# A change to a kernel

A Trainium2 kernel in Tile. Each change is traced through the code before it is run; then its result is given, and at the end why.

## The inputs

From the reference program:

~~~python
D_MODEL = 1024
BATCH = 1
SEQ = 1024
DEPTH = 1
DEC_BATCH = 8
DEC_SEQ = 4
PAST_LEN = 2048
PAGE_SIZE = 128
D_CONV = 512
CONV_WIDTH = 31
HEAD_DIM = 64
HEADS_PER_GROUP = 4
GROUPS = ((128, 1), (512, 4), (2048, 16))
N_ATT_HEADS = HEADS_PER_GROUP * len(GROUPS)
D_ATT = N_ATT_HEADS * HEAD_DIM
D_ATT_OUT = HEADS_PER_GROUP * HEAD_DIM
D_FF = ((8 * D_MODEL + 3 * 256 - 1) // (3 * 256)) * 256
D_PLE = 256
BLK = 128
N_IN = 2 * D_CONV + 3 * D_ATT + 2 * D_MODEL
EPS = 1e-6
NEG_INF = -1e30
kernel_name = "hybrid_conformer_dilated_attn_decode_step"
_first_inputs = setup_inputs
_narrow_inputs = setup_inputs
~~~

The reference program's inputs, by name, type and shape:

~~~text
x_prompt: float32 [1, 1024, 1024]
x_sample: float32 [8, 4, 1024]
state_conv: float32 [1, 8, 30, 512]
cache_kv_g0: float32 [1, 8, 128, 2, 4, 64]
cache_kv_g1: float32 [1, 8, 512, 2, 4, 64]
cache_kv_g2: float32 [1, 8, 2048, 2, 4, 64]
p_prompt: float32 [1, 1, 1024, 256]
p_sample: float32 [1, 8, 4, 256]
g_mix: float32 [1, 1024]
w_in: float32 [1, 1024, 5376]
w_dw: float32 [1, 31, 512]
b_dw: float32 [1, 512]
ln_g: float32 [1, 512]
ln_b: float32 [1, 512]
w_conv_out: float32 [1, 512, 1024]
w_att_out: float32 [1, 256, 1024]
w_out: float32 [1, 1024, 1024]
g_ffn: float32 [1, 1024]
w_ffn_gate: float32 [1, 1024, 2816]
w_ffn_up: float32 [1, 1024, 2816]
w_ffn_down: float32 [1, 2816, 1024]
g_ple: float32 [1, 1024]
w_ple_gate: float32 [1, 1024, 1024]
w_ple: float32 [1, 256, 1024]
g_final: float32 [1024]
~~~

## The kernel

This version passes the check below. Parts that the changes do not touch are left out, as marked.

~~~python
import math
from collections import deque
from contextlib import ExitStack
import concourse.bass as bass
import concourse.tile as tile
from concourse import mybir
from concourse._compat import with_exitstack
F32 = mybir.dt.float32
F32R = mybir.dt.float32r
I32 = mybir.dt.int32
AF = mybir.ActivationFunctionType
OP = mybir.AluOpType
AX = mybir.AxisListType.X
PSUM = bass.MemoryType.PSUM
DRAM = bass.MemoryType.DRAM
D = 1024
DC = 512
TP = 1024
T = 1056
NCH = 3
C = 352
CP = (352, 352, 320)
KD = 8
FT = 22
F_CHUNKS = (6, 6, 5, 5)
EPS = 1e-6
NEG = -1e30
DIL = (1, 4, 16)
NB = (8, 8, 8)
SOFF = (0, 132, 261, 390)
V_MIX, V_FFN, V_PLE, V_FIN, V_BDW, V_LNG, V_LNB, V_WDW = 0, 8, 16, 24, 32, 36, 40, 44
V_N = V_WDW + 4 * 31
PRIO = 300
Q = 264
NS = 2
KEPT = (2, 3, 4, 5, 6)
@with_exitstack
def hybrid_layer(ctx: ExitStack, tc: tile.TileContext, I, O):
    nc = tc.nc
    te, ve, ac, gp, sy = nc.tensor, nc.vector, nc.scalar, nc.gpsimd, nc.sync
    def pool(name, **kw):
        return tc.tile_pool(name=name, bufs=1, reuse_waits="tile", **kw)
    consts = ctx.enter_context(pool("consts"))
    dram = ctx.enter_context(tc.tile_pool(name="dram", bufs=1, space=DRAM))
    wp = ctx.enter_context(pool("w"))
    hs_ = ExitStack()
    hp = hs_.enter_context(pool("h"))
    psx = ctx.enter_context(tc.tile_pool(name="psx", bufs=2, space=PSUM, reuse_waits="tile"))
    ident = consts.tile([128, 128], F32, name="ident")
    ones = consts.tile([128, 128], F32, name="ones")
    vec = consts.tile([128, V_N], F32, name="vec")
    ve.memset(ones, 1.0)
    def vcol(i):
        return vec[:, i:i + 1]
# ... lines 55 to 59 left out
    for i in range(FT):
        order += [(I["w_fg"][i], 8, "pair"), (I["w_fu"][i], 8, "pair")]
    for fc, nf in enumerate(F_CHUNKS):
        order += [(I["w_fd"][fc, i, :, :nf], nf) for i in range(8)]
    order += [(I["w_pg"][i], 8) + ("kept",) * (i in KEPT) for i in range(8)]
    order += [(I["w_pg"][i], 8) for i in range(7) if i not in KEPT]
    order = deque(order)
    staged, ready = deque(), deque()
    keep = [None]
    last_act = [None]
    def stage():
        if order:
            src, n, *kind = order.popleft()
            st = wp.tile([128, 8, 128], F32, name="wst", tag="wst", bufs=2)
            sy.dma_start(st[:, :n, :], src)
            staged.append((st, n, *kind))
    def prepare():
        if staged and "pair" not in staged[0]:
            st, n, *kind = staged.popleft()
            p, b = (keep[0], len(KEPT)) if kind else (wp, 2)
            hi = p.tile([128, 8, 128], F32R, name="whi", tag="whi", bufs=b)
            lo = p.tile([128, 8, 128], F32R, name="wlo", tag="wlo", bufs=b)
            with tc.high_priority(offset=PRIO):
                last_act[0] = ac.activation(hi[:, :n, :], st[:, :n, :], AF.Copy)
                ve.tensor_tensor(lo[:, :n, :], st[:, :n, :], hi[:, :n, :].bitcast(F32), op=OP.subtract)
            ready.append((hi, lo))
            stage()
    def slab():
        if not ready:
            prepare()
        w = ready.popleft()
        prepare()
        return w
    def mm3(ps, w, ks, rhs):
        hi, lo = w
        n = len(ks)
        for i, (k, (rh, rl)) in enumerate(zip(ks, rhs)):
            te.matmul(ps, hi[:, k, :], rh, start=(i == 0), stop=False)
            te.matmul(ps, hi[:, k, :], rl, start=False, stop=False)
            te.matmul(ps, lo[:, k, :], rh, start=False, stop=(i == n - 1))
    STEPS = ("M1", "M5", "M6", "M3", "M7", "M2", "M4")
    def pair_parts(px, n_pairs):
        tags = ((wp, "whi"), (wp, "wlo"), (px, "wx"))
        count = [0]
        def part(x, k):
            p, tag = tags[count[0] % 3]
            count[0] += 1
            t = p.tile([128, 2, k, 128], F32R, name="wq", tag=tag, bufs=2)
            last_act[0] = ac.activation(t[:, 0], x, AF.Copy)
            ve.tensor_tensor(t[:, 1], x, t[:, 0].bitcast(F32), op=OP.subtract)
            return t
        def total(a, b, op, k):
            t = px.tile([128, k, 128], F32, name="ws", tag="ws", bufs=3)
            ve.tensor_tensor(t, a, b, op=op)
            return t
# ... lines 115 to 120 left out
            def s1_():
                sums[1] = total(a21, a22, OP.add, k)
                return part(sums[1], k)
            yield s1_
            def s2_():
                sums[2] = total(sums[1], a11, OP.subtract, k)
                return part(sums[2], k)
# ... lines 128 to 131 left out
            def last():
                t = part(a22, k)
                stage()
                stage()
                return t
            yield last
    class Parts:
        def __init__(self, px, n_pairs, ahead=5):
            self.it, self.ahead, self.made = pair_parts(px, n_pairs), ahead, deque()
        def make(self):
            with tc.high_priority(offset=PRIO):
                f = next(self.it, None)
                if f:
                    self.made.append(f())
        def next(self):
            while len(self.made) <= self.ahead:
                n = len(self.made)
                self.make()
                if len(self.made) == n:
                    break
            return self.made.popleft()
    def mm_part(ps, w, h, start, k):
        for i in range(k):
            te.matmul(ps, w[:, 0, i], h[:, 0, i], start=start and i == 0, stop=False, skip_group_check=True)
            te.matmul(ps, w[:, 0, i], h[:, 1, i], start=False, stop=False, skip_group_check=True)
            te.matmul(ps, w[:, 1, i], h[:, 0, i], start=False, stop=i == k - 1, skip_group_check=True)
    def split(hi, lo, x):
        ac.activation(hi, x, AF.Copy)
        ve.tensor_tensor(lo, x, hi.bitcast(F32), op=OP.subtract)
    def split_gain(hi, lo, x, g):
        ac.activation(hi, x, AF.Copy, scale=g)
        ve.scalar_tensor_tensor(lo, x, g, hi.bitcast(F32), op0=OP.mult, op1=OP.subtract)
    copies = deque()
    def pace(n=1):
        for _ in range(n):
            if copies and last_act[0] is not None:
                dst, src = copies.popleft()
                with tc.issue_after(last_act[0].ins):
                    ac.dma_start(dst, src)
    for nm, rows in (("kg1", 128), ("vg1", 128), ("kg2", 128), ("vg2", 128)):
        for q in range(4):
            copies.append((O["o_" + nm][32 * q:32 * q + 32], I[nm][32 * q:32 * q + 32, 1:, :]))
    for nm in ("kg0", "vg0"):
        copies.append((O["o_" + nm], I[nm][0:32, 4:, :]))
    for b in range(8):
        for q in range(4):
            copies.append((O["o_rest2"][b, 32 * q:32 * q + 32], I["rest2"][b, 32 * q:32 * q + 32]))
    bg, bga = deque(), deque()
    def pump(n, q=None):
        q = bg if q is None else q
        for _ in range(n):
            if q:
                q.popleft()()
    def misc():
        return psx.tile([128, 512], F32, name="misc", tag="misc")
    J3 = (0, 128, 224)
    def rstd_cols(p, sqs, n=float(D)):
        w = 3 * len(sqs)
        ps = misc()
        for i, sq in enumerate(sqs):
            sq = sq if isinstance(sq, list) else [sq]
            for j, o in enumerate(J3):
                for n_, s_ in enumerate(sq):
                    te.matmul(ps[:, 3 * i + j:3 * i + j + 1], s_[:, o:o + 128], ones[:, 0:1],
                              start=n_ == 0, stop=n_ == len(sq) - 1)
        t = p.tile([128, 3, 9], F32, name="nv", tag="nv", bufs=2)
# ... lines 198 to 200 left out
        ve.tensor_scalar(yi, v.bitcast(I32), 1, None, op0=OP.logical_shift_right)
# ... lines 202 to 207 left out
    def rstd_rows(cols, i=0):
        ps = misc()
        for j, o in enumerate(J3):
            te.transpose(ps[:, o:o + 128], cols[:, 3 * i + j:3 * i + j + 1].to_broadcast([128, 128]), ident)
        return ps[:, :C]
    def rstd(p, sq):
        return rstd_rows(rstd_cols(p, [sq]))
    def new_h():
        hi = hp.tile([128, KD, C], F32R, name="hhi", tag="hhi", bufs=3)
        lo = hp.tile([128, KD, C], F32R, name="hlo", tag="hlo", bufs=3)
        return hi, lo
    hT = [None] * NCH
    def pairs(t, n=KD):
        hi, lo = t
        return [(hi[:, k, :], lo[:, k, :]) for k in range(n)]
    ple_d = dram.tile([128, KD, T], F32, name="pled")
    gc_d = [dram.tile([128, T], F32, name=f"gcd{m}") for m in range(KD)]
    ga_d = [dram.tile([128, 2, T], F32, name=f"gad{m}") for m in range(KD)]
    x_d = [dram.tile([128, T], F32, name=f"xd{m}") for m in range(KD)]
    mid_d = [dram.tile([128, T], F32, name=f"midd{f}") for f in range(FT)]
    c_d = [dram.tile([128, 4, C], F32, name=f"cd{c}") for c in range(NCH)]
    scr = [dram.tile([3, 32, 256], F32, name=f"scr{g}") for g in range(3)]
    evs = ExitStack()
    ev = evs.enter_context(pool("ev"))
    def et_tile():
        return ev.tile([128, T], F32, name="et", tag="et", bufs=2)
    p1 = ExitStack()
    mm1 = p1.enter_context(tc.tile_pool(name="mm1", bufs=6, space=PSUM, reuse_waits="tile"))
    def mmtile(p):
        return p.tile([128, 512], F32, name="mm", tag="mm")
    p0 = ExitStack()
    xp = p0.enter_context(pool("x"))
    pin = xp.tile([128, NCH, 2, C], F32, name="pin")
    phl = xp.tile([128, 2, NCH, 2, C], F32R, name="phl")
# ... lines 242 to 244 left out
    for c in range(NCH):
        x = xp.tile([128, KD, C], F32, name="x", tag="x", bufs=3)
        xt.append(x)
    def load_x(c):
        for q in range(4):
            sy.dma_start(xt[c][:, 2 * q:2 * q + 2], I["x"][c, :, 2 * q:2 * q + 2])
    load_x(0)
    sy.dma_start(vec, I["vec"])
    sy.dma_start(ident, I["ident"])
    for c in range(1, NCH):
        sy.dma_start(pin[:, c], I["p"][c])
    stage()
    load_x(1)
    load_x(2)
    split(phl[:, 0, 0], phl[:, 1, 0], pin[:, 0])
    wple = slab()
    def squares(c):
        x = xt[c]
        sqs = []
        for q in range(4):
            sq = xp.tile([128, 2, C], F32, name="sq", tag="sq", bufs=8)
            ac.activation(sq, x[:, 2 * q:2 * q + 2], AF.Square)
            sqs.append(sq)
        if c == 0:
            for q in range(1, 4):
                ve.tensor_tensor(sqs[0], sqs[0], sqs[q], op=OP.add)
        else:
            gp.tensor_tensor(sqs[0], sqs[0], sqs[1], op=OP.add)
            ve.tensor_tensor(sqs[2], sqs[2], sqs[3], op=OP.add)
            ve.tensor_tensor(sqs[0], sqs[0], sqs[2], op=OP.add)
# ... lines 275 to 277 left out
    def scale(c, r):
        x = xt[c]
        hT[c] = hi, lo = new_h()
        for k in range(KD):
            ve.scalar_tensor_tensor(x[:, k], x[:, k], vcol(V_MIX + k), r, op0=OP.mult, op1=OP.mult)
            ac.activation(hi[:, k], x[:, k], AF.Copy)
            (gp if k % 2 else ve).tensor_tensor(lo[:, k], x[:, k], hi[:, k].bitcast(F32), op=OP.subtract)
    def ple_tiles(m0, w):
        ets = [xp.tile([128, T], F32, name="pe", tag="pe", bufs=5) for _ in range(4)]
        for c in range(NCH):
            for m in range(4):
                ps = mmtile(mm1)
                mm3(ps[:, :C], w, [2 * m, 2 * m + 1],
                    [(phl[:, 0, c, k], phl[:, 1, c, k]) for k in range(2)])
                ac.activation(ets[m][:, c * C:(c + 1) * C], ps[:, :C], AF.Copy)
        for m in range(4):
            sy.dma_start(ple_d[:, m0 + m], ets[m])
    with tc.high_priority(offset=PRIO):
        cols = [rstd_cols(xp, [squares(0)]), rstd_cols(xp, [squares(c) for c in (1, 2)])]
        scale(0, rstd_rows(cols[0]))
# ... lines 298 to 301 left out
    with tc.high_priority(offset=PRIO):
# ... lines 303 to 306 left out
    def proj(evac, psp):
        w = slab()
        for c in range(NCH):
            ps = mmtile(psp)
            mm3(ps[:, :C], w, range(KD), pairs(hT[c]))
            with tc.high_priority(offset=PRIO):
                evac(c, ps)
        if psp is mm1:
            pace(1)
    cv = ExitStack()
    up = cv.enter_context(pool("u"))
    acc = up.tile([128, 4, T], F32, name="acc")
    U = up.tile([128, 4, 30 + TP], F32, name="U")
    Us = up.tile([128, 4, 8, 34], F32, name="Us")
    win = up.tile([128, 32, 31], F32, name="win")
    ve.memset(U[:, :, 0:30], 0.0)
    sy.dma_start(Us, I["state"])
    def conv_ops(ct):
        w0 = V_WDW + 31 * ct
        def first():
            ve.tensor_scalar(acc[:, ct, :TP], U[:, ct, :TP], vcol(w0), vcol(V_BDW + ct),
                             op0=OP.mult, op1=OP.add)
        bg.append(first)
        def tap(j):
            def f():
                ve.scalar_tensor_tensor(acc[:, ct, :TP], U[:, ct, j:j + TP], vcol(w0 + j),
                                        acc[:, ct, :TP], op0=OP.mult, op1=OP.add)
            return f
        for j in range(1, 31):
            bg.append(tap(j))
        def samp():
            u = Us[:, ct]
            src = bass.AP(tensor=u.tensor, offset=u.offset, ap=[u.ap[0], [34, 8], [1, 4], [1, 31]])
            wv = vec[:, w0:w0 + 31]
            wb = wv[:, None, :].to_broadcast([128, 32, 31]).rearrange("p (b n) j -> p b n j", n=4)
            w4 = win.rearrange("p (b n) j -> p b n j", n=4)
            ve.tensor_tensor(w4, src, wb, op=OP.mult)
        def samp2():
            so = acc[:, ct, TP:].rearrange("p (n b) -> p b n", b=8)
            w4 = win.rearrange("p (b n) j -> p b n j", n=4)
            ve.tensor_reduce(so, w4, axis=AX, op=OP.add)
            ve.tensor_scalar(acc[:, ct, TP:], acc[:, ct, TP:], vcol(V_BDW + ct), None, op0=OP.add)
        bg.append(samp)
        bg.append(samp2)
    def layer_norm():
        s2s = []
        for c in range(NCH):
            a = acc[:, :, c * C:(c + 1) * C]
            t = up.tile([128, 2, C], F32, name="lt", tag="lt", bufs=2)
            ve.tensor_tensor(t, a[:, :2], a[:, 2:], op=OP.add)
            ve.tensor_tensor(t[:, 0], t[:, 0], t[:, 1], op=OP.add)
            ps = misc()
            te.matmul(ps[:, :C], ones, t[:, 0], start=True, stop=True)
            s2 = up.tile([128, C], F32, name="ls", tag="ls", bufs=3)
            for k in range(4):
# ... lines 362 to 364 left out
                else:
                    q = up.tile([128, C], F32, name="lq", tag="lq", bufs=2)
                    ac.activation(q, a[:, k], AF.Square)
                    ve.tensor_tensor(s2, s2, q, op=OP.add)
            s2s.append(s2)
        cols = rstd_cols(up, s2s, float(DC))
        for c in range(NCH):
# ... lines 372 to 377 left out
    for ct in range(4):
        sig = et_tile()
        proj(lambda c, ps: ac.activation(sig[:, c * C:(c + 1) * C], ps[:, :C], AF.Sigmoid), mm1)
        def glu(c, ps):
            n = CP[c]
            ve.tensor_tensor(U[:, ct, 30 + c * C:30 + c * C + n], ps[:, :n], sig[:, c * C:c * C + n],
                             op=OP.mult)
            if n < C:
                ve.tensor_tensor(Us[:, ct, :, 30:34].rearrange("p b n -> p n b"),
                                 ps[:, n:C].rearrange("p (n b) -> p n b", b=8),
                                 sig[:, TP:].rearrange("p (n b) -> p n b", b=8), op=OP.mult)
        proj(glu, mm1)
        conv_ops(ct)
    sy.dma_start(O["o_convp"], U[:, :, TP:TP + 30])
    sy.dma_start(O["o_convs"], Us)
    for dst in gc_d + [d[:, 0] for d in ga_d]:
        et = et_tile()
        proj(lambda c, ps: ac.activation(et[:, c * C:(c + 1) * C], ps[:, :C], AF.Sigmoid), mm1)
        sy.dma_start(dst, et)
    pump(1000)
    with tc.high_priority():
        layer_norm()
# ... lines 400 to 403 left out
    ohi = op_.tile([128, 2, T], F32R, name="ohi")
    olo = op_.tile([128, 2, T], F32R, name="olo")
    sp = os_.enter_context(pool("samp", side="right"))
    p2 = ExitStack()
    ap_ = p2.enter_context(pool("att"))
    psm = p2.enter_context(tc.tile_pool(name="mm2", bufs=2, space=PSUM, reuse_waits="tile"))
    pss = p2.enter_context(tc.tile_pool(name="ps_s", bufs=2, space=PSUM, reuse_waits="tile"))
    psn = p2.enter_context(tc.tile_pool(name="ps_n", bufs=1, space=PSUM, reuse_waits="tile"))
    ap_.tile([128, 3, 8, 2], F32, name="mcol", tag="mcol", bufs=2)
    for nm, sh, b in ([(f"vt{g}", [128, 8, 2, 65], 1) for g in range(3)] +
                      [("pt", [128, 512], 2), ("bcot", [128, 2, 512], 2), ("negm", [128, 3, 8, 2], 1),
                       ("rl", [128, 8], 2), ("S2", [128, 2, 1024], 1), ("S1", [128, 2, 1536], 1),
                       ("mrow", [2, TP], 1), ("bias", [128, 2, 256], 1)] +
                      [(nm, [128, T], 1) for nm in "qkv"] + [("S0", [128, 2, 1920], 1)]):
        ap_.tile(sh, F32, name=nm, tag=nm, bufs=b)
    CK = 8
    oacc = sp.tile([128, 3, 64], F32, name="oacc")
    sv = sp.tile([128, 8, 3], F32, name="sv")
    def sample_ops(g):
        n_new = 4 if g == 0 else 1
        nk = 128 + n_new
        st = {}
        def load():
            st["s"] = sp.tile([128, 132], F32, name="sc", tag="sc", bufs=1)
            st["b"] = sp.tile([128, 132], F32, name="sbias", tag="sbias", bufs=1)
            sy.dma_start(st["b"][:, :nk], I["sbias"][:, SOFF[g]:SOFF[g + 1]])
            st["q"] = a = sp.tile([128, 64], F32, name="sq", tag="sq", bufs=2)
            sy.dma_start(a, scr[g][0].rearrange("t (h d) -> (t h) d", d=64))
            for i, nm in ((1, "k"), (2, "v")):
                st[nm] = b = sp.tile([128, 4, 64], F32, name="sn" + nm, tag="sn" + nm, bufs=1)
                if g == 0:
                    for j in range(4):
                        sy.dma_start(b[32 * j:32 * j + 32],
                                     scr[g][i].rearrange("(n b) (h d) -> (b h) n d", n=4, d=64))
                else:
                    sy.dma_start(b[:, 0], scr[g][i].rearrange("t (h d) -> (t h) d", d=64))
        def k_part(kt, off, n):
            gp.tensor_tensor(kt, kt, st["q"][:, None, :].to_broadcast([128, n, 64]), op=OP.mult)
            ve.tensor_reduce(st["s"][:, off:off + n], kt, axis=AX, op=OP.add)
        def smax():
            s = st["s"][:, :nk]
            ve.tensor_tensor(s, s, st["b"][:, :nk], op=OP.add)
            ve.tensor_reduce(sv[:, 0, g:g + 1], s, axis=AX, op=OP.max)
            ve.tensor_scalar(sv[:, 1, g:g + 1], sv[:, 0, g:g + 1], -1.0, None, op0=OP.mult)
            ac.activation(s, s, AF.Exp, bias=sv[:, 1, g:g + 1], accum_out=sv[:, 2, g:g + 1])
        def v_part(vt, off, n):
            gp.tensor_tensor(vt, vt, st["s"][:, off:off + n, None].to_broadcast([128, n, 64]), op=OP.mult)
            if not st.get("o"):
                ve.tensor_reduce(oacc[:, g], vt.rearrange("p n d -> p d n"), axis=AX, op=OP.add)
                st["o"] = True
                return
            if n > 1:
                pr = sp.tile([128, 64], F32, name="pr", tag="pr", bufs=2)
                ve.tensor_reduce(pr, vt.rearrange("p n d -> p d n"), axis=AX, op=OP.add)
            else:
                pr = vt[:, 0]
            ve.tensor_tensor(oacc[:, g], oacc[:, g], pr, op=OP.add)
        def steps(nm, part):
            for i in range(0, 128, CK):
                def f(i=i):
                    kt = sp.tile([128, CK, 64], F32, name="kt", tag="kt", bufs=4)
                    sy.dma_start(kt, I[f"{nm}g{g}"][:, i:i + CK, :])
                    part(kt, i, CK)
                bg.append(f)
            bg.append(lambda: part(st[nm][:, :n_new], 128, n_new))
        bg.append(load)
        steps("k", k_part)
        bg.append(smax)
        steps("v", v_part)
    def sample_out():
        ve.tensor_reduce(sv[:, 3, 0:1], sv[:, 0], axis=AX, op=OP.max)
        ve.tensor_scalar(sv[:, 3, 1:2], sv[:, 3, 0:1], -1.0, None, op0=OP.mult)
        ac.activation(sv[:, 4], sv[:, 0], AF.Exp, bias=sv[:, 3, 1:2])
        ve.tensor_tensor(sv[:, 5], sv[:, 4], sv[:, 2], op=OP.mult)
        ve.tensor_reduce(sv[:, 6, 0:1], sv[:, 5], axis=AX, op=OP.add)
        ve.reciprocal(sv[:, 6, 1:2], sv[:, 6, 0:1])
        ve.tensor_scalar(sv[:, 7], sv[:, 4], sv[:, 6, 1:2], None, op0=OP.mult)
        ve.tensor_scalar(oacc[:, 0], oacc[:, 0], sv[:, 7, 0:1], None, op0=OP.mult)
        for g in (1, 2):
            ve.scalar_tensor_tensor(oacc[:, 0], oacc[:, g], sv[:, 7, g:g + 1], oacc[:, 0],
                                    op0=OP.mult, op1=OP.add)
        ps = misc()
        te.transpose(ps[:64, :128], oacc[:, 0], ident)
        so = sp.tile([128, 2, 32], F32, name="so")
        src = ps[:64, :128].rearrange("d (t h) -> d h t", h=4)
        for e in range(2):
            ve.tensor_copy(so[64 * e:64 * e + 64], src[:, e::2, :])
        split(ohi[:, :, TP:], olo[:, :, TP:], so)
    def group_view(t, g):
        return t[:, :TP].rearrange("p (r u) -> p u r", r=DIL[g])
    def evac_group(t, g, c, ps, i):
        d, n = DIL[g], CP[c]
        def cp(out, src):
            if i == 3:
                ve.tensor_copy(out, src)
            else:
                ac.activation(out, src, AF.Copy, scale=0.125 if i == 0 else 1.0)
        if d == 1:
            cp(t[:, c * C:(c + 1) * C], ps[:, :C])
            return
        u0, un = c * C // d, n // d
        cp(group_view(t, g)[:, u0:u0 + un, :], ps[:, :n].rearrange("p (u r) -> p u r", r=d))
        if n < C:
            cp(t[:, TP:], ps[:, n:C])
    def blocks(g):
        if g == 0:
            return [(128 * b, 128 * max(b - 1, 0), 256 if b else 128, 0 if b else 128) for b in range(8)]
        if g == 1:
            return [(256 * r + 128 * ub, 256 * r, 128 + 128 * ub, 128 - 128 * ub)
                    for r in range(4) for ub in range(2)]
        return [(128 * j, 128 * j, 128, 0) for j in range(8)]
    BL = [blocks(g) for g in range(3)]
    SW = [sum(b[2] for b in BL[g]) for g in range(3)]
    def softmax_ops(pair, S, VT, mcol):
        st = {}
        def rows(g, hf):
            def f():
                if "row" not in st:
                    st["row"] = ap_.tile([2, TP], F32, name="mrow", tag="mrow", bufs=1)
                mrow = st["row"]
                ps = misc()
                for b in range(4):
                    te.transpose(ps[0:2, 128 * b:128 * b + 128], mcol[:, g, 4 * hf + b, :], ident)
                if g == 0:
                    ve.tensor_copy(mrow[:, 512 * hf:512 * hf + 512], ps[0:2, :])
                    return
                d = DIL[g]
                nat = mrow.rearrange("e (u r) -> e u r", r=d)[:, :, d // 2 * hf:d // 2 * (hf + 1)]
                ve.tensor_tensor(nat, nat, ps[0:2, :].rearrange("e (r u) -> e u r", r=d // 2), op=OP.max)
            return f
        def back():
            mrow = st["row"]
            mrow2 = ap_.tile([128, 2, 512], F32, name="mrow2", tag="bcot", bufs=2)[0:2].rearrange(
                "e a b -> e (a b)")
            ve.tensor_copy(mrow2.rearrange("e (r u) -> e r u", r=16),
                           mrow.rearrange("e (u r) -> e r u", r=16))
            ps = misc()
            for g in range(3):
                for b in range(8):
                    if g == 0:
                        src = mrow[:, 128 * b:128 * b + 128]
                    elif g == 1:
                        r, ub = b // 2, b % 2
                        src = mrow.rearrange("e (u r) -> e r u", r=4)[:, r, 128 * ub:128 * ub + 128]
                    else:
                        src = mrow2[:, 128 * b:128 * b + 128]
                    i = 2 * (8 * g + b)
                    te.transpose(ps[:, i:i + 2], src, ident[0:2, 0:2])
            st["neg"] = ap_.tile([128, 3, 8, 2], F32, name="negm", tag="negm", bufs=1)
            ve.tensor_scalar(st["neg"].rearrange("p g b e -> p (g b e)"), ps[:, :48], -1.0, None,
                             op0=OP.mult)
        ops = [rows(g, hf) for g in range(3) for hf in range(2)] + [back]
        for e in range(2):
            hd = {}
            def begin(hd=hd):
                hd["N"] = [psn.tile([128, 512], F32, name=f"N{i}", tag=f"N{i}") for i in range(2)]
                hd["started"] = [False, False]
            def pv(hd, bank, out, vk, p):
                te.matmul(out, vk, p, start=not hd["started"][bank], stop=False, skip_group_check=True)
                hd["started"][bank] = True
# ... lines 564 to 570 left out
            def part_op(i0, e=e, hd=hd, todo=todo):
                def f():
                    if i0 == 0:
                        begin(hd)
                    part = todo[i0:i0 + 4]
                    Nb = hd["N"]
                    ps = pss.tile([128, 512], F32, name="ps_s", tag="ps_s")
                    for i, (g, b, kb, so, head, off, nk) in enumerate(part):
                        if head:
                            sb = S[g][:, e, off:off + nk]
                            ac.activation(sb, sb, AF.Exp, bias=st["neg"][:, g, b, e:e + 1])
                    for i, (g, b, kb, so, head, off, nk) in enumerate(part):
                        te.transpose(ps[:, 128 * i:128 * i + 128], S[g][:, e, so:so + 128], ident)
                    pt = ap_.tile([128, 512], F32, name="pt", tag="pt", bufs=2)
                    n = 128 * len(part)
                    if pair or (i0 // 4) % 2:
                        ac.activation(pt[:, :n], ps[:, :n], AF.Copy)
                    else:
                        ve.tensor_copy(pt[:, :n], ps[:, :n])
                    for i, (g, b, kb, so, head, off, nk) in enumerate(part):
                        p = pt[:, 128 * i:128 * i + 128]
                        vk = VT[g][:, kb, e, :]
                        if g == 0:
                            pv(hd, b // 4, Nb[b // 4][:65, 128 * (b % 4):128 * (b % 4) + 128], vk, p)
                        elif g == 1:
                            r, ub = b // 2, b % 2
                            pv(hd, ub, Nb[ub][:65].rearrange("p (u r) -> p r u", r=4)[:, r, :], vk, p)
                        else:
                            for hf in range(2):
                                pv(hd, hf,
                                   Nb[hf][:65].rearrange("p (u r) -> p r u", r=16)[:, 2 * b:2 * b + 2, :],
                                   vk, p.rearrange("k (r u) -> k r u", r=2)[:, :, 32 * hf:32 * hf + 32])
                return f
            ops += [part_op(i0) for i0 in range(0, len(todo), 4)]
            def recip(e=e, hd=hd):
                t = ap_.tile([128, 2, 512], F32, name="lrow", tag="bcot", bufs=2)
                ps = misc()
                for hf in range(2):
                    ac.activation(t[64:65, hf], hd["N"][hf][64:65, :], AF.Copy)
                for b in range(8):
                    te.transpose(ps[:, b:b + 1], t[64:65, b // 4, 128 * (b % 4):128 * (b % 4) + 128],
                                 ident[64:65, 64:65])
                hd["rl"] = ap_.tile([128, 8], F32, name="rl", tag="rl", bufs=2)
                ve.reciprocal(hd["rl"], ps[:, :8])
            def fin(hf, e=e, hd=hd):
                def f():
                    t = ap_.tile([128, 2, 512], F32, name="bcot", tag="bcot", bufs=2)
                    ps = misc()
                    for b in range(4):
                        te.transpose(ps[:64, 128 * b:128 * b + 128],
                                     hd["rl"][:, 4 * hf + b:4 * hf + b + 1].to_broadcast([128, 64]), ident)
                    ac.activation(t[:64, 0], ps[:64, :], AF.Copy)
                    h = slice(64 * e, 64 * e + 64)
                    ve.tensor_tensor(t[h, 1], hd["N"][hf][:64, :], t[:64, 0], op=OP.mult)
                    s = slice(512 * hf, 512 * hf + 512)
                    split(ohi[h, pair, s], olo[h, pair, s], t[h, 1])
                return f
            ops += [recip, fin(0), fin(1)]
        bga.extend(ops)
    for pair in range(2):
        S, VT = [], []
        mcol = ap_.tile([128, 3, 8, 2], F32, name="mcol", tag="mcol", bufs=2)
        for g in range(3):
            bt = ap_.tile([128, 2, 256 if g < 2 else 128], F32, name="bias", tag="bias", bufs=1)
            sy.dma_start(bt, I[f"bias{g}"][pair])
            qkv = []
            for i, nm in enumerate("qkv"):
                t = ap_.tile([128, T], F32, name=nm, tag=nm, bufs=1)
                qkv.append(t)
                proj(lambda c, ps: evac_group(t, g, c, ps, i), psm)
                if i == 1:
                    q, k = qkv
                    s = ap_.tile([128, 2, SW[g]], F32, name=f"S{g}", tag=f"S{g}", bufs=1)
                    S.append(s)
                    off = 0
                    for b0 in range(0, 8, 2):
                        pss2 = [pss.tile([128, 2, 256], F32, name="ps_s", tag="ps_s") for e in range(2)]
                        for b in (b0, b0 + 1):
                            q0, k0, nk, _ = BL[g][b]
                            for e in range(2):
                                h = slice(64 * e, 64 * e + 64)
                                te.matmul(pss2[e][:, b - b0, :nk], q[h, q0:q0 + 128], k[h, k0:k0 + nk],
                                          start=True, stop=True)
                        for b in (b0, b0 + 1):
                            q0, k0, nk, o = BL[g][b]
                            for e in range(2):
                                ve.tensor_tensor_reduce(out=s[:, e, off:off + nk], in0=pss2[e][:, b - b0, :nk],
                                                        in1=bt[:, e, o:o + nk], scale=1.0, scalar=-3e38,
                                                        op0=OP.add, op1=OP.max,
                                                        accum_out=mcol[:, g, b, e:e + 1])
                            off += nk
            v = qkv[2]
            for i, t in ((0, k), (1, v)):
                if g == 0:
                    sy.dma_start(O["o_p0"][i, pair], t[:, 896:1024])
                elif g == 1:
                    sy.dma_start(O["o_p1"][i, pair],
                                 t[:, :TP].rearrange("p (r u) -> p r u", r=4)[:, :, 128:])
                else:
                    sy.dma_start(O["o_p2"][i, pair], t[:, :TP])
            vt = ap_.tile([128, 8, 2, 65], F32, name=f"vt{g}", tag=f"vt{g}", bufs=1)
            VT.append(vt)
            ve.memset(vt[:, :, :, 64:65], 1.0)
            for b0 in range(0, 8, 4):
                ps = misc()
                for b in range(4):
                    te.transpose(ps[:, 128 * b:128 * b + 128],
                                 v[:, 128 * (b0 + b):128 * (b0 + b) + 128], ident)
                for e in range(2):
                    ac.activation(vt[:, b0:b0 + 4, e, :64],
                                  ps.rearrange("p (b e d) -> p b e d", b=4, e=2)[:, :, e, :], AF.Copy)
            ps = misc()
            for i in range(3):
                te.transpose(ps[0:32, 128 * i:128 * i + 128], qkv[i][:, TP:], ident)
            st = ap_.tile([32, 3, 128], F32, name="stok", tag="bcot", bufs=2)
            ac.activation(st, ps[0:32, :384].rearrange("p (i f) -> p i f", i=3), AF.Copy)
            sy.dma_start(scr[g][:, :, 128 * pair:128 * pair + 128].rearrange("i t f -> t i f"), st)
            sy.dma_start(O["o_new"][g, :, :, 128 * pair:128 * pair + 128].rearrange("i t f -> t i f"),
                         st[:, 1:, :])
        softmax_ops(pair, S, VT, mcol)
        pump(1000, bga)
    cT = []
    for c in range(NCH):
        hi, lo = new_h()
        for q in range(2):
            et = et_tile()
            e2 = et[:, :2 * C].rearrange("p (k t) -> p k t", k=2)
            sy.dma_start(e2, c_d[c][:, 2 * q:2 * q + 2])
            split(hi[:, 2 * q:2 * q + 2], lo[:, 2 * q:2 * q + 2], e2)
        cT.append((hi, lo))
    for m in range(KD):
        if m % 2 == 0:
            w = slab()
        et = et_tile()
        sy.dma_start(et, gc_d[m])
        for c in range(NCH):
            s = slice(c * C, (c + 1) * C)
            ps = mmtile(psm)
            mm3(ps[:, :C], w, range(4 * (m % 2), 4 * (m % 2) + 4), pairs(cT[c], 4))
            ve.tensor_tensor(et[:, s], ps[:, :C], et[:, s], op=OP.mult)
        sy.dma_start(ga_d[m][:, 1], et)
    for g in range(3):
        sample_ops(g)
    bg.append(sample_out)
    pump(len(bg))
    p2.close()
    evs.close()
    mm = ctx.enter_context(tc.tile_pool(name="mm3", bufs=6, space=PSUM, reuse_waits="tile"))
    ga_dma = [None]
    def ga_load(c, m):
        s = slice(c * C, (c + 1) * C)
        t = lp.tile([128, 2, C], F32, name="ga", tag="ga", bufs=6)
        ga_dma[0] = sy.dma_start(t, ga_d[m][:, :, s])
        return t
    sqa = [None] * NCH
    def cs_(c):
        return slice(c * C, (c + 1) * C)
    def accum_sq(p, c, m, end=False, at=None, into=None):
        x = x1[:, m if at is None else at, cs_(c)]
        if m == 0:
            sqa[c] = p.tile([128, C], F32, name="sqa", tag="sqa", bufs=3) if into is None else into
            ac.activation(sqa[c], x, AF.Square)
        else:
            t = p.tile([128, C], F32, name="sqt", tag="sqt", bufs=2)
            ac.activation(t, x, AF.Square)
            if end:
                sqa[c] = [sqa[c], t]
            else:
                ve.tensor_tensor(sqa[c], sqa[c], t, op=OP.add)
    def to_input(p, c, m, gain, into):
        accum_sq(p, c, m, into=into)
        hi, lo = hT[c]
        split_gain(hi[:, m], lo[:, m], x1[:, m, cs_(c)], vcol(gain + m))
    def norm_done(p, cs):
        cols = rstd_cols(p, [sqa[c] for c in cs])
        for i, c in enumerate(cs):
            ac.activation(rT[:, cs_(c)], rstd_rows(cols, i), AF.Copy)
    mix0 = ExitStack()
    lm = mix0.enter_context(pool("mix0"))
    mixes = [(lm.tile([128, KD, C], F32R, name="mh"), lm.tile([128, KD, C], F32R, name="ml")),
             new_h(), new_h()]
    late = ExitStack()
    lp = late.enter_context(pool("late"))
    ga_next = ga_load(0, 0)
    for m in range(KD):
        if m % 4 == 0:
            w = slab()
        for c in range(NCH):
            s = slice(c * C, (c + 1) * C)
            ga = ga_next if c + m == 0 else ga_load(c, m)
            ps = mmtile(mm)
            mm3(ps[:, :C], w, [2 * (m % 4), 2 * (m % 4) + 1],
                [(ohi[:, k, s], olo[:, k, s]) for k in range(2)])
            ve.tensor_tensor(ga[:, 0], ps[:, :C], ga[:, 0], op=OP.mult)
            gp.tensor_tensor(ga[:, 0], ga[:, 0], ga[:, 1], op=OP.add)
            split(mixes[c][0][:, m], mixes[c][1][:, m], ga[:, 0])
    os_.close()
    late.close()
    xp1 = ctx.enter_context(pool("x1", side="right"))
    x1 = xp1.tile([128, KD, T], F32, name="x1")
    rT = xp1.tile([128, T], F32, name="r")
# ... lines 772 to 774 left out
    KH = KD // 2
    B = {}
    def blk(s, k, t):
        o = (2 * s + t) * Q
        return x1[:, KH * k:KH * k + KH, o:o + Q]
    def put(j, s, x):
        split(B[j, s][:, 0], B[j, s][:, 1], x)
    def room(steps):
        for j in steps:
            for s in range(NS):
                B[j, s] = fh.tile([128, 2, KH, Q], F32R, name="hq", tag="hq", bufs=NS * len(steps))
    room(("M1", "M5"))
    def sets(m, t):
        return x1[:, m].rearrange("p (s t q) -> p s t q", s=NS, t=2)[:, :, t]
    lq = ExitStack()
    lp = lq.enter_context(pool("lateq"))
    def x_load(m):
        for c in (1, 2, 0):
            with tc.issue_after(ga_dma[0].ins):
                sy.dma_start(x1[:, m:m + 2, cs_(c)], I["x"][c, :, m:m + 2])
# ... lines 795 to 832 left out
        ve.tensor_tensor(blk(s, 1, 0), blk(s, 1, 0), blk(s, 0, 0), op=OP.subtract)
        put("M4", s, blk(s, 1, 0))
    for f in range(FT):
        X, V, Z, G, U = ({} for _ in range(5))
        for j in STEPS:
            w = parts.next()
            for s in range(NS):
# ... lines 840 to 848 left out
                if j == "M1":
                    G[s] = fe.tile([128, 2, Q], F32, name="fg", tag="fg", bufs=3)
                    ac.activation(G[s][:, 0], bank, AF.Copy)
                elif j == "M5":
                    U[s] = fe.tile([128, Q], F32, name="fu", tag="fu", bufs=3)
# ... lines 854 to 883 left out
    msts = [msp.tile([128, T], F32, name=f"mst{i}") for i in range(3)]
    fp = fs.enter_context(pool("ffn", side="right"))
    rooms = [fp.tile([128, 2, T], F32R, name=f"mid{i}") for i in range(max(F_CHUNKS) + 1)]
    nfc = len(F_CHUNKS)
    mids = deque()
    def mid_load(f):
        st, mid = msts[f % len(msts)], rooms[-1 - f % len(rooms)]
        sy.dma_start(st, mid_d[f])
        with tc.high_priority(offset=2 * PRIO):
            split(mid[:, 0], mid[:, 1], st)
        mids.append((mid[:, 0], mid[:, 1]))
# ... lines 895 to 915 left out
    def y_out(c, r):
        for k in range(0, KD, 2):
            y = lp2.tile([128, 2, C], F32, name="y", tag="y", bufs=4)
            (ve if c == 2 else gp).tensor_tensor(y, x1[:, k:k + 2, cs_(c)], r[:, None, :].to_broadcast([128, 2, C]),
                                                 op=OP.mult)
            (sy if k % 4 else ac).dma_start(O["o_y"][c, :, k:k + 2], y)
    pls = [None] * NCH
    wpg = [None] * KD
    for cs, ms in (((0, 1), range(KD)), ((2,), (7, 2, 3, 4, 5, 6, 0, 1))):
        for i, m in enumerate(ms):
# ... lines 926 to 928 left out
            for c in cs:
                s = slice(c * C, (c + 1) * C)
                pl = lp2.tile([128, C], F32, name="pl", tag="pl", bufs=6)
# ... lines 932 to 934 left out
                sg = lp2.tile([128, C], F32, name="sg", tag="sg", bufs=3)
# ... lines 936 to 948 left out
def _layout(inp):
# ... lines 950 to 952 left out
    out = {}
    def tok(xp, xs, kt):
        x = np.concatenate([xp[0], xs.transpose(1, 0, 2).reshape(32, -1)], axis=0)
        return np.ascontiguousarray(x.T.reshape(kt, 128, NCH, C).transpose(2, 1, 0, 3))
    out["x"] = tok(a["x_prompt"], a["x_sample"], 8)
    out["p"] = tok(a["p_prompt"][0], a["p_sample"][0], 2)
    def tiles(w):
        K, M = w.shape
        return np.ascontiguousarray(w.reshape(K // 128, 128, M // 128, 128).transpose(2, 1, 0, 3))
    def slabs(w):
        t = tiles(w)
        n = 8 // t.shape[2]
        return np.ascontiguousarray(
            t.reshape(t.shape[0] // n, n, 128, t.shape[2], 128).transpose(0, 2, 1, 3, 4)
            .reshape(t.shape[0] // n, 128, 8, 128))
# ... lines 968 to 972 left out
    for pair in range(2):
# ... lines 974 to 990 left out
    def cols(v):
        return v.reshape(-1, 128).T
# ... lines 993 to 996 left out
    st = np.zeros((128, 4, 8, 34), f)
# ... lines 998 to 1000 left out
    for i, nm in enumerate("kv"):
# ... lines 1002 to 1033 left out
_OUTS = {
# ... lines 1035 to 1053 left out
    def prompt(a, n):
        return a.reshape(2, 2, 2, 64, n).transpose(4, 0, 1, 2, 3).reshape(1, 1, n, 2, 4, 64)
# ... lines 1056 to 1058 left out
    new = r["o_new"].reshape(3, 2, 4, 8, 4, 64).transpose(0, 1, 3, 2, 4, 5)
# ... lines 1060 to 1063 left out
        both = []
# ... lines 1065 to 1067 left out
        res.append(np.stack(both, axis=3))
# ... lines 1069 to 1072 left out
def _program(shapes):
    import concourse.bacc as bacc
    nc = bacc.Bacc("TRN2", target_bir_lowering=False, num_devices=1)
    I = {k: nc.dram_tensor("in_" + k, s, F32, kind="ExternalInput").ap() for k, s in shapes.items()}
    O = {k: nc.dram_tensor(k, s, F32, kind="ExternalOutput").ap() for k, s in _OUTS.items()}
    with tile.TileContext(nc, schedule_with_timeline_sim=True) as tc:
        hybrid_layer(tc, I, O)
    return nc
def kernel(**inputs):
    from concourse.bass_utils import run_bass_kernel_spmd as _run
    arrays = _layout(inputs)
    nc = _program({k: v.shape for k, v in arrays.items()})
    r = _run(nc, [{"in_" + k: v for k, v in arrays.items()}], core_ids=[0])
    return _collect(r.results[0])
~~~

## The check

Each version is built for the chip and then run in the instruction-level simulator with its race detector on. The run must end, and the outputs must be finite and agree with the reference within bounds. A version can fail by a data race, a semaphore race, a deadlock, NaN or inf, wrong values, a read of memory that it has not written, or a refusal by the build. The simulator fills memory that was never written with NaN and refuses most reads of bytes that still belong to an earlier tile. Tile gives a tile its slot at its first write; tiles of one tag take their slots in the order in which the code first writes them, while other ready work may be reordered; a deadlock over slots is found when the kernel is built.

## Change 1, to the kernel above

~~~diff
--- before.py
+++ after.py
@@ -31,6 +31,7 @@
 V_MIX, V_FFN, V_PLE, V_FIN, V_BDW, V_LNG, V_LNB, V_WDW = 0, 8, 16, 24, 32, 36, 40, 44
 V_N = V_WDW + 4 * 31
 PRIO = 300
+PACE = 5
 Q = 264
 NS = 2
 KEPT = (2, 3, 4, 5, 6)
@@ -226,7 +227,7 @@
     x_d = [dram.tile([128, T], F32, name=f"xd{m}") for m in range(KD)]
     mid_d = [dram.tile([128, T], F32, name=f"midd{f}") for f in range(FT)]
     c_d = [dram.tile([128, 4, C], F32, name=f"cd{c}") for c in range(NCH)]
-    scr = [dram.tile([3, 32, 256], F32, name=f"scr{g}") for g in range(3)]
+    scr = [[dram.tile([3, 32, 128], F32, name=f"scr{i}{g}") for g in range(3)] for i in range(2)]
     evs = ExitStack()
     ev = evs.enter_context(pool("ev"))
     def et_tile():
@@ -416,27 +417,29 @@
                        ("mrow", [2, TP], 1), ("bias", [128, 2, 256], 1)] +
                       [(nm, [128, T], 1) for nm in "qkv"] + [("S0", [128, 2, 1920], 1)]):
         ap_.tile(sh, F32, name=nm, tag=nm, bufs=b)
-    CK = 8
+    CK, HK = 8, 64
     oacc = sp.tile([128, 3, 64], F32, name="oacc")
     sv = sp.tile([128, 8, 3], F32, name="sv")
-    def sample_ops(g):
+    vacc = sp.tile([128, CK, 64], F32, name="vacc")
+    both = sp.tile([128, 64], F32, name="both")
+    ve.tensor_tensor(both, ident[:, :64], ident[:, 64:], op=OP.add)
+    def rows(t, width, first, pair, n):
+        return bass.AP(tensor=t.tensor, offset=t.offset + 2 * pair * width + first,
+                       ap=[[4 * width, 32], [width, 2], [1, n]])
+    def sample_ops(pair, g):
         n_new = 4 if g == 0 else 1
-        nk = 128 + n_new
+        nk = HK + n_new
         st = {}
         def load():
-            st["s"] = sp.tile([128, 132], F32, name="sc", tag="sc", bufs=1)
-            st["b"] = sp.tile([128, 132], F32, name="sbias", tag="sbias", bufs=1)
-            sy.dma_start(st["b"][:, :nk], I["sbias"][:, SOFF[g]:SOFF[g + 1]])
+            st["s"] = sp.tile([128, HK + 4], F32, name="sc", tag="sc", bufs=2)
+            st["b"] = b = sp.tile([128, HK + 4], F32, name="sbias", tag="sbias", bufs=2)
+            gp.memset(b[0:64, HK:], NEG)
+            for hf in range(2):
+                n = nk if hf else HK
+                sy.dma_start(b[64 * hf:64 * hf + 64, :n], rows(I["sbias"], SOFF[3], SOFF[g] + HK * hf, pair, n))
             st["q"] = a = sp.tile([128, 64], F32, name="sq", tag="sq", bufs=2)
-            sy.dma_start(a, scr[g][0].rearrange("t (h d) -> (t h) d", d=64))
-            for i, nm in ((1, "k"), (2, "v")):
-                st[nm] = b = sp.tile([128, 4, 64], F32, name="sn" + nm, tag="sn" + nm, bufs=1)
-                if g == 0:
-                    for j in range(4):
-                        sy.dma_start(b[32 * j:32 * j + 32],
-                                     scr[g][i].rearrange("(n b) (h d) -> (b h) n d", n=4, d=64))
-                else:
-                    sy.dma_start(b[:, 0], scr[g][i].rearrange("t (h d) -> (t h) d", d=64))
+            for hf in range(2):
+                sy.dma_start(a[64 * hf:64 * hf + 64], scr[pair][g][0].rearrange("t (e d) -> (t e) d", d=64))
         def k_part(kt, off, n):
             gp.tensor_tensor(kt, kt, st["q"][:, None, :].to_broadcast([128, n, 64]), op=OP.mult)
             ve.tensor_reduce(st["s"][:, off:off + n], kt, axis=AX, op=OP.add)
@@ -447,48 +450,68 @@
             ve.tensor_scalar(sv[:, 1, g:g + 1], sv[:, 0, g:g + 1], -1.0, None, op0=OP.mult)
             ac.activation(s, s, AF.Exp, bias=sv[:, 1, g:g + 1], accum_out=sv[:, 2, g:g + 1])
         def v_part(vt, off, n):
-            gp.tensor_tensor(vt, vt, st["s"][:, off:off + n, None].to_broadcast([128, n, 64]), op=OP.mult)
-            if not st.get("o"):
-                ve.tensor_reduce(oacc[:, g], vt.rearrange("p n d -> p d n"), axis=AX, op=OP.add)
-                st["o"] = True
-                return
-            if n > 1:
-                pr = sp.tile([128, 64], F32, name="pr", tag="pr", bufs=2)
-                ve.tensor_reduce(pr, vt.rearrange("p n d -> p d n"), axis=AX, op=OP.add)
+            p = st["s"][:, off:off + n, None].to_broadcast([128, n, 64])
+            if off == 0:
+                gp.tensor_tensor(vacc, vt, p, op=OP.mult)
             else:
-                pr = vt[:, 0]
-            ve.tensor_tensor(oacc[:, g], oacc[:, g], pr, op=OP.add)
+                gp.tensor_tensor(vt, vt, p, op=OP.mult)
+                ve.tensor_tensor(vacc[:, :n], vacc[:, :n], vt, op=OP.add)
+        def kt_tile():
+            return sp.tile([128, CK, 64], F32, name="kt", tag="kt", bufs=4)
         def steps(nm, part):
-            for i in range(0, 128, CK):
+            for i in range(0, HK, CK):
                 def f(i=i):
-                    kt = sp.tile([128, CK, 64], F32, name="kt", tag="kt", bufs=4)
-                    sy.dma_start(kt, I[f"{nm}g{g}"][:, i:i + CK, :])
+                    kt = kt_tile()
+                    for hf in range(2):
+                        sy.dma_start(kt[64 * hf:64 * hf + 64].rearrange("p n d -> p (n d)"),
+                                     rows(I[f"{nm}g{g}"], 128 * 64, (HK * hf + i) * 64, pair, CK * 64))
                     part(kt, i, CK)
                 bg.append(f)
-            bg.append(lambda: part(st[nm][:, :n_new], 128, n_new))
+            def new():
+                kt = kt_tile()
+                src = scr[pair][g]["qkv".index(nm)]
+                gp.memset(kt[0:64, :n_new], 0.0)
+                if g == 0:
+                    for j in range(4):
+                        sy.dma_start(kt[64 + 16 * j:80 + 16 * j, :4],
+                                     src.rearrange("(n b) (e d) -> (b e) n d", n=4, d=64))
+                else:
+                    sy.dma_start(kt[64:, 0], src.rearrange("t (e d) -> (t e) d", d=64))
+                part(kt[:, :n_new], HK, n_new)
+            bg.append(new)
         bg.append(load)
         steps("k", k_part)
         bg.append(smax)
         steps("v", v_part)
-    def sample_out():
+        bg.append(lambda: ve.tensor_reduce(oacc[:, g], vacc.rearrange("p n d -> p d n"), axis=AX, op=OP.add))
+    def sample_out(pair):
         ve.tensor_reduce(sv[:, 3, 0:1], sv[:, 0], axis=AX, op=OP.max)
-        ve.tensor_scalar(sv[:, 3, 1:2], sv[:, 3, 0:1], -1.0, None, op0=OP.mult)
+        ps = misc()
+        te.transpose(ps[0:1, :128], sv[:, 3, 0:1], ident)
+        room = sp.tile([128, CK, 64], F32, name="kt", tag="kt", bufs=4)
+        row, ow = room[0:1, 0:2], room[:, 2:4].rearrange("p a b -> p (a b)")[:, :65]
+        o, so = room[0:64, 4], room[:, 5, :32]
+        ve.tensor_copy(row.rearrange("o h t -> o (h t)"), ps[0:1, :128])
+        ve.tensor_tensor(row[:, 0], row[:, 0], row[:, 1], op=OP.max)
+        ve.tensor_copy(row[:, 1], row[:, 0])
+        te.transpose(ps[:, 128:129], row.rearrange("o h t -> o (h t)"), ident[0:1, 0:1])
+        ve.tensor_scalar(sv[:, 3, 1:2], ps[:, 128:129], -1.0, None, op0=OP.mult)
         ac.activation(sv[:, 4], sv[:, 0], AF.Exp, bias=sv[:, 3, 1:2])
         ve.tensor_tensor(sv[:, 5], sv[:, 4], sv[:, 2], op=OP.mult)
-        ve.tensor_reduce(sv[:, 6, 0:1], sv[:, 5], axis=AX, op=OP.add)
-        ve.reciprocal(sv[:, 6, 1:2], sv[:, 6, 0:1])
-        ve.tensor_scalar(sv[:, 7], sv[:, 4], sv[:, 6, 1:2], None, op0=OP.mult)
-        ve.tensor_scalar(oacc[:, 0], oacc[:, 0], sv[:, 7, 0:1], None, op0=OP.mult)
+        ve.tensor_reduce(ow[:, 64:65], sv[:, 5], axis=AX, op=OP.add)
+        ve.tensor_scalar(ow[:, :64], oacc[:, 0], sv[:, 4, 0:1], None, op0=OP.mult)
         for g in (1, 2):
-            ve.scalar_tensor_tensor(oacc[:, 0], oacc[:, g], sv[:, 7, g:g + 1], oacc[:, 0],
+            ve.scalar_tensor_tensor(ow[:, :64], oacc[:, g], sv[:, 4, g:g + 1], ow[:, :64],
                                     op0=OP.mult, op1=OP.add)
         ps = misc()
-        te.transpose(ps[:64, :128], oacc[:, 0], ident)
-        so = sp.tile([128, 2, 32], F32, name="so")
-        src = ps[:64, :128].rearrange("d (t h) -> d h t", h=4)
+        te.matmul(ps[:64, :65], both, ow, start=True, stop=True)
+        ve.reciprocal(sv[:64, 6, 0:1], ps[:64, 64:65])
+        ve.tensor_scalar(o, ps[:64, :64], sv[:64, 6, 0:1], None, op0=OP.mult)
+        ps = misc()
+        te.transpose(ps[:64, :64], o, ident[:64, :64])
         for e in range(2):
-            ve.tensor_copy(so[64 * e:64 * e + 64], src[:, e::2, :])
-        split(ohi[:, :, TP:], olo[:, :, TP:], so)
+            ve.tensor_copy(so[64 * e:64 * e + 64], ps[:64, :64].rearrange("d (t e) -> d e t", e=2)[:, e])
+        split(ohi[:, pair, TP:], olo[:, pair, TP:], so)
     def group_view(t, g):
         return t[:, :TP].rearrange("p (r u) -> p u r", r=DIL[g])
     def evac_group(t, g, c, ps, i):
@@ -638,6 +661,7 @@
                 t = ap_.tile([128, T], F32, name=nm, tag=nm, bufs=1)
                 qkv.append(t)
                 proj(lambda c, ps: evac_group(t, g, c, ps, i), psm)
+                pump(PACE)
                 if i == 1:
                     q, k = qkv
                     s = ap_.tile([128, 2, SW[g]], F32, name=f"S{g}", tag=f"S{g}", bufs=1)
@@ -684,11 +708,15 @@
                 te.transpose(ps[0:32, 128 * i:128 * i + 128], qkv[i][:, TP:], ident)
             st = ap_.tile([32, 3, 128], F32, name="stok", tag="bcot", bufs=2)
             ac.activation(st, ps[0:32, :384].rearrange("p (i f) -> p i f", i=3), AF.Copy)
-            sy.dma_start(scr[g][:, :, 128 * pair:128 * pair + 128].rearrange("i t f -> t i f"), st)
+            sy.dma_start(scr[pair][g].rearrange("i t f -> t i f"), st)
             sy.dma_start(O["o_new"][g, :, :, 128 * pair:128 * pair + 128].rearrange("i t f -> t i f"),
                          st[:, 1:, :])
+            sample_ops(pair, g)
+        bg.append(lambda pair=pair: sample_out(pair))
         softmax_ops(pair, S, VT, mcol)
-        pump(1000, bga)
+        while bga:
+            pump(4, bga)
+            pump(2)
     cT = []
     for c in range(NCH):
         hi, lo = new_h()
@@ -709,9 +737,7 @@
             mm3(ps[:, :C], w, range(4 * (m % 2), 4 * (m % 2) + 4), pairs(cT[c], 4))
             ve.tensor_tensor(et[:, s], ps[:, :C], et[:, s], op=OP.mult)
         sy.dma_start(ga_d[m][:, 1], et)
-    for g in range(3):
-        sample_ops(g)
-    bg.append(sample_out)
+        pump(PACE)
     pump(len(bg))
     p2.close()
     evs.close()
@@ -719,7 +745,7 @@
     ga_dma = [None]
     def ga_load(c, m):
         s = slice(c * C, (c + 1) * C)
-        t = lp.tile([128, 2, C], F32, name="ga", tag="ga", bufs=6)
+        t = lp.tile([128, 2, C], F32, name="ga", tag="ga", bufs=12)
         ga_dma[0] = sy.dma_start(t, ga_d[m][:, :, s])
         return t
     sqa = [None] * NCH
~~~

### Trace

1. The hunks in order.
- `PACE = 5`: a constant.
- `scr`: three DRAM tiles [3,32,256] become six [3,32,128], indexed [pair][g].
- Sample setup: adds `HK = 64`, `vacc` [128,8,64], `both` [128,64] and `rows()`. `sample_ops(pair, g)` uses `sc` and `sbias` of 68 columns, bufs 2. Tags `snk` and `snv` go.
- `v_part`: accumulates in `vacc`; tag `pr` goes. `steps` loads two key halves into partitions 0-63 and 64-127, and `new` uses tag `kt`.
- `sample_out(pair)`: three `misc()` banks, one `kt` slot, and a matmul with `both`.
- Pair loop: `pump(PACE)` after each projection, a write to `scr[pair][g]`, `sample_ops` queued there, and bga mixed with bg.
- Gate loop: `pump(PACE)`. The late `sample_ops` block goes.
- `ga`: bufs 6 to 12.

2. Row mapping. Old partition 4t+h held token t, head h. `rows` gives offset `2*pair*width + first` with steps [4·width,32], [width,2], so element (t,e) is row 4t+2·pair+e and lands on partition 64·hf+2t+e. For k, width is 128·64 = 8192 and first is (64·hf+i)·64. Trip i=0, hf=0 starts at key 0. Trip i=32, hf=1 starts at key 96. The last, i=56, hf=1, covers keys 120..127. The run of 512 floats is 8 keys. For row 127 the final element is inside the array. The pair value is a parameter of `sample_ops`, and `i=i` is bound.

3. Are the DMA shapes acceptable? Destination `kt[64 * hf:64 * hf + 64].rearrange("p n d -> p (n d)")` is [64,512] and source is [32,2,512]. Both hold 32768 elements in the same order. The SBUF side steps partitions in dim 0 only, which is what the Trainium skill's DMA rules require; the split sits on the DRAM side. By its rule on slowest dims, 64 and 32 give 16 engines. Whether the builder demands identical shape tuples is not shown by the printed lines, and remains a residual risk. `sbias` goes the same way with width `SOFF[3]` = 390: for g=0 columns 0..63, then 64..131; for g=2 columns 261..324, then 325..389.

4. New keys. For g=0, `src.rearrange("(n b) (e d) -> (b e) n d", n=4, d=64)` has b step 128 and e step 64, count 2, so (b e) merges into 16 rows. They go to partitions 64+16j+2b+e, which is t = 8j+b. All four n are present in `:4`. For g=1 and g=2, `kt[64:, 0]` takes 64 rows of 64. Partitions 0-63 get `gp.memset(kt[0:64, :n_new], 0.0)`. Thus `kt[:, :n_new]` is fully written, without NaN.

5. Does the lower half add false keys? Its scores are q·0 = 0, and `gp.memset(b[0:64, HK:], NEG)` fills columns 64..67. After the addition they are -1e30, and Exp gives 0. On partitions 64-127 with n_new=1, columns 65..67 of `b` are unwritten, but `smax` takes `:nk` = 65. `s` columns 0..63 come from eight k trips, 64.. from `new`. No unwritten byte is read.

6. `v_part`: off 0 writes all of `vacc` (8 slots). Trips 8..56 add n=8, and the new trip adds n=4 or 1 over `vacc[:, :n]`. The closing reduce fills `oacc[:, g]`. The next group's off-0 write overwrites `vacc` only after that reduce in program order, a WAR that Tile tracks on one tile. All operands of the GpSimd products are SBUF: kt, vacc, sc, sq.

7. Queue order by hand. One group queues 1+9+1+9+1 = 21 entries. Pair 0: after g0, 21; g1's three pumps leave 6, then 27; g2's leave 12, then 33, and 34 with `sample_out(0)`. Softmax has 7+2·(9+3) = 31 ops if `todo` holds the 35 128-key parts of `BL` (those lines of softmax_ops are left out), so 8 rounds pump 16, leaving 18. Pair 1 g0 pumps 15, leaving 3, the last being `sample_out(0)`. FIFO places it ahead of pair 1's `smax`, so `sv` and `oacc` of pair 0 are consumed first. The end is 37-16 = 21, and 8·5 in the gate loop drains it; `pump(len(bg))` covers any remainder. Conv ops cannot remain at entry because `pump(1000)` drained them.

8. Is scr written before it is read? `sy.dma_start(scr[pair][g].rearrange("i t f -> t i f"), st)` precedes `sample_ops(pair, g)`, and every load pops later. Separate tiles per pair remove reuse. Indices "qkv" → 0,1,2 match the `stok` slots. The DRAM tiles are Tile tracked, so a read waits on the writing DMA's completion.

9. `sample_out`, first bank. Transpose of `sv[:, 3, 0:1]` gives [1,128]. `row` is `room[0:1, 0:2]`, i.e. 128 floats, with row[0]=half 0 and row[1]=half 1. Max, copy, then transpose with `ident[0:1, 0:1]` gives [128,1] at column 128. That second transpose may clear bits, but data at 0..127 was already copied and nothing accumulates. The shared maximum is therefore equal for partitions p and p+64.

10. Combination. `ow[:, :64]` sums oacc_g·exp(m_g-M), and `ow[:, 64:65]` sums exp(m_g-M)·l_g. `both` is ident[:, :64]+ident[:, 64:], with a 1 where p mod 64 = m. The matmul contracts 128 partitions to [64,65], adding the halves. The reciprocal of column 64 scales rows. All these tensor_scalar operations take one PSUM tensor at most, and their scalars are SBUF columns. In float32 the result is the same softmax as before, merely regrouped.

11. Output. Transposing `o` [64,64] gives out[d, 2t+e]; `"d (t e) -> d e t"` picks [:, e] of 32 tokens. `so[64e+d]`, split to `ohi[:, pair, TP:]`, matches the old h = 2·pair+e placement. The slices of `room` are disjoint: 0:2, 2:4, 4 and 5. Both partition halves of `so` are written.

12. Slots. Could interleaving close a cycle? `kt` (4) tiles live within one entry. `sq`, `sc` and `sbias` (2) live for one group, and groups run in order. `misc` (2) is taken and consumed inside each op; no pumped entry runs while a caller still needs a misc tile. `N0`/`N1` remain held across entries, but sample entries take none of them. Banks: 2 psx + 2 mm2 + 2 ps_s + 2 N = 8, unchanged.

13. Names. `rows` inside `softmax_ops` and `room` inside `sample_out` are locals, while the later `def room(steps)` is bound afterwards. `st` in the pair loop does not touch the one inside `sample_ops`.

14. Space. In samp, bytes gained are vacc 2048, both 256 and about 32 net for sc/sbias; lost are snk+snv 2048, pr 512 and so 256. It shrinks. `ga` adds 6·2816 = 16896. Around late: h 67584, w about 24576, consts about 1.7K, ohi/olo 16896, samp about 13K, mix0 22528 and late 33792, together roughly 176 KiB against about 208. `late.close()` precedes x1, so x1 sees no growth.

15. PSUM neighbours. The open accumulation in N0/N1 shares no bank with `misc`, so a start-flag clear in `sample_out` cannot touch it.

16. Weighing. No fault was found in layout, order, slots or space. The riskiest new access is the `rows(...)` DMA with its [32,2,n] source against a [64,n] destination; the line giving `ap=[[4 * width, 32], [width, 2], [1, n]]` closes its addresses, and only builder shape strictness stays open. The forecast is that the version passes.

Verdict before the run: it passes the check (chance of passing: 80 in 100).

### Result

The version passed the check. It also gave the right result on a Trainium2 chip.

## Why change 1 passed

A near version read memory that it had not written, or went out of bounds:

~~~text
RuntimeError: Attempt to read data for sbuf tensor ohi_2914 (id: 165) accessed memory that's potentially conflicting with
  - pe_458 (line 287, id: 52)
~~~

From that version to this one:

~~~diff
--- before.py
+++ after.py
@@ -713,5 +713,5 @@
                          st[:, 1:, :])
             sample_ops(pair, g)
-        bg.append(lambda: sample_out(pair))
+        bg.append(lambda pair=pair: sample_out(pair))
         softmax_ops(pair, S, VT, mcol)
         while bga:
@@ -746,5 +746,5 @@
     def ga_load(c, m):
         s = slice(c * C, (c + 1) * C)
-        t = lp.tile([128, 2, C], F32, name="ga", tag="ga", bufs=6)
+        t = lp.tile([128, 2, C], F32, name="ga", tag="ga", bufs=12)
         ga_dma[0] = sy.dma_start(t, ga_d[m][:, :, s])
         return t
~~~

The easiest place to break was the binding of `pair` in `bg.append(lambda pair=pair: sample_out(pair))`. The entry is queued at the end of one pair trip but popped later.

Pair 0 leaves 34 entries before softmax. With the 35 key parts that `BL` gives there are 31 softmax ops, so 8 rounds of `pump(2)` leave 18. Three `pump(PACE)` calls in pair 1's first group leave 3, the last being `sample_out` for pair 0. It is popped in the next group, when the loop variable is already 1.

With `lambda: sample_out(pair)`, both calls would therefore run `split(ohi[:, pair, TP:], olo[:, pair, TP:], so)` with pair 1. Nothing else prints a write of the sample columns `ohi[:, 0, TP:]`. The later `[(ohi[:, k, s], olo[:, k, s]) for k in range(2)]` reads them at k = 0 in chunk c = 2.

The near version's message fits: a read of `ohi` met bytes of an earlier tile, `pe_458`. It does not print the index, so the k = 0 sample columns are the likely ones.

The default argument fixes 0 and 1 at queueing, so both halves are written. The other line that differs, `bufs=12` for `ga`, changes only the number of slots for that tag and writes no part of `ohi`. That closures look up a loop variable when called is a rule of the Python code. The refusal of another tile's bytes is the checker's rule.

The trace in hindsight. The forecast was right, and steps 2 to 12 support the row mapping, the DRAM handoff, the arithmetic and the slots. The deciding risk is missing, however. Step 7 places `sample_out(0)` in pair 1's trip with 3 entries left, but never asks which `pair` it sees. Step 2 checks only `i=i` and the parameter of `sample_ops`, and step 13 lists names without the lambda. Step 16 ranks the `rows(...)` DMA as riskiest instead. Recounted: 31 softmax ops, remainders 18, 3, 37 and 21, 8 PSUM banks, 16896 added bytes for `ga`. Step 7's op count rested on the left-out `todo` lines. The result settles the doubt on shapes in steps 3 and 16: [32,2,n] into [64,n] was accepted.

To carry over. When a change queues closures in a loop and pops them in later trips, find the trip in which each is popped and check that every loop variable it uses is bound at queueing, then that each slice of the output still has its writer.
